# A change to a kernel

A Trainium2 kernel in raw Bass. Each change is traced through the code before it is run; then its result is given, and at the end why.

## The inputs

From the reference program:

~~~python
D_MODEL = 1024
BATCH = 1
SEQ = 1024
DEPTH = 1
SSM_WIDTH = 512
SSM_GROUP = 16
SSM_GROUPS = SSM_WIDTH // SSM_GROUP
SSM_STATE = 64
ATT_HEADS = 8
ATT_HEAD_DIM = 64
ATT_WIDTH = ATT_HEADS * ATT_HEAD_DIM
KV_LATENT = 128
IDX_HEADS = 4
IDX_HEAD_DIM = 64
TOPK_MAX = 256
Q_BLOCK = 128
FFN_HIDDEN = ((-(-8 * D_MODEL // 3) + 255) // 256) * 256
IN_SIZES = (SSM_WIDTH, ATT_WIDTH, KV_LATENT, IDX_HEADS * IDX_HEAD_DIM, IDX_HEAD_DIM, IDX_HEADS, D_MODEL, D_MODEL)
D_IN = sum(IN_SIZES)
EPS = 1e-6
D_A = 512
D_B = 512
N_HEADS = 8
HEAD_DIM = 64
D_C = N_HEADS * HEAD_DIM
CONV_WIDTH = 31
CHUNK = 128
N_GROUPS_B = 4
GROUP_DIM_B = D_B // N_GROUPS_B
N_BRANCHES = 3
SPLIT_SIZES = (N_BRANCHES * D_MODEL, 2 * D_A, D_A, 2 * D_B, D_B, D_C, D_C, D_C, D_C, N_HEADS)
N_IN = N_BRANCHES * D_MODEL + 3 * D_A + 3 * D_B + 4 * D_C + N_HEADS
_first_inputs = second_inputs
_narrow_inputs = second_inputs
_drawn_inputs = setup_inputs
def setup_inputs(seed=0):
    out = dict(first_inputs(seed))
    for name, value in second_inputs(seed + 1).items():
        if name != "x":
            out[name + "_2"] = value
    return out
def setup_inputs(seed=0):
    import zlib
    import numpy as np
    out = dict(_drawn_inputs(seed))
    spreads = {}
    factors = {'norm1_g': 4.098,
     'ssm_a_re': 64.0,
     'ssm_a_im': 42.072,
     'ssm_log_dt': 48.152,
     'ssm_b_re': 58.04,
     'ssm_b_im': 63.072,
     'ssm_c_re': 59.2,
     'ssm_c_im': 58.544,
     'b_ssm_glu': 8.0,
     'kv_norm_g': 7.339,
     'idx_k_norm_g': 8.0,
     'q_norm_g_2': 2.845,
     'k_norm_g_2': 2.746}
    for name, (base, spread) in spreads.items():
        noise = np.random.default_rng([zlib.crc32(name.encode()), seed]).standard_normal(out[name].shape)
        drawn = base * np.exp(spread * noise) if base else spread * noise
        out[name] = jnp.asarray(drawn.astype(out[name].dtype))
    for name, factor in factors.items():
        out[name] = (out[name] * factor).astype(out[name].dtype)
    return out
~~~

## The kernel

This version passes the check below. Parts that the changes do not touch are left out, as marked.

~~~python
import math
from contextlib import ExitStack
# ... lines 3 to 8 stand in the diff
ACT = mybir.ActivationFunctionType
AX = mybir.AxisListType
ds = bass.ds
P = 128
SEQ = 1024
D = 1024
KD = D // P
TT = SEQ // P
HALF = 512
EPS = 1e-6
NEG = -1e30
# ... lines 20 to 25 left out
HEADS, HD = 8, 64
LAT = 128
IDX_HEADS = 4
TOPK = 256
FFN = 2816
FT = FFN // P
IN_XS, IN_Q, IN_GA, IN_GB = 0, 512, 1476, 2500
KI_TILE = 7
D_A = 512
# ... lines 35 to 37 left out
W2_Q, W2_K, W2_V, W2_CZ, W2_F = 6144, 6656, 7168, 7680, 8192
# ... lines 39 to 44 left out
SLOTS, SLOT_CHUNKS = 4, 9
# ... lines 46 to 52 left out
def chained(eng, sem):
    state = {"n": 0, "base": 0}
    def step(ins):
        state["n"] += 1
        ins.then_inc(sem, 1)
        eng.wait_ge(sem, state["base"] + state["n"])
    def enter(i, per):
        state["start"] = state["n"]
        state["base"] = i * per
        state["per"] = per
    def leave(times):
        assert state["n"] - state["start"] == state["per"], state
        state["n"] = state["start"] + state["per"] * times
        state["base"] = 0
    step.enter, step.leave = enter, leave
    return step
def weight_plan():
    one, alone = (1, 1, 1, 1), (1, 2, 3, 4)
    stages = [("mod1", 4, one, 0, alone), ("xs", 1, one, 4, alone),
              ("in2", 2, one, 4, alone), ("ssm_out", 4, (1, 2, 1, 2), 6, (1, 3, 4, 6)),
              ("att_out", 4, one, 4, alone), ("w_out", 2, one, 4, alone), ("ffn_up", 11, one, 4, alone),
              ("ffn_down", 8, one, 1, one), ("a_in", 2, one, 4, alone), ("a_z", 1, one, 4, alone),
# ... lines 75 to 84 stand in the diff
PLAN = weight_plan()
def out_tile_plan():
    counts = [("x_t", 8), ("norm1", 1), ("xs", 4), ("in2", 8), ("c_norm", 1), ("ki_norm", 1), ("idx", 24),
# ... lines 88 to 94 stand in the diff
        n += k
    return plan
TILE = out_tile_plan()
# ... lines 98 to 105 left out
FULL_TILES = TOPK // P
def mask_at(qt):
    return P * qt * (qt + 1) // 2
OUT_OF_REACH = -3.0e38
# ... lines 110 to 112 left out
def build_program(nc, x, c, w_mod, b_mod, norm1_g, w_in, ssm_a_re, ssm_a_im, ssm_log_dt, ssm_b_re, ssm_b_im,
# ... lines 114 to 117 left out
    ctx = ExitStack()
    with ctx:
        def sb(name, shape, dt=F32):
            return ctx.enter_context(nc.sbuf_tensor(name, shape, dt))
        def sem(name):
            return ctx.enter_context(nc.semaphore(name))
        arena = sb("arena", [P, 198 * 256])
        w_ukT_buf, w_uv_buf = sb("w_ukT", [P, 4, P]), sb("w_uv_sb", [P, HEADS * HD])
        def at(kib, *shape):
            n = math.prod(shape)
            flat = arena[:, int(kib * 256):int(kib * 256) + n]
            names = "abcde"[:len(shape)]
            if len(shape) == 1:
                return flat
            sizes = {k: v for k, v in zip(names, shape)}
            return flat.rearrange(f"p ({' '.join(names)}) -> p {' '.join(names)}", **sizes)
        uT = at(0, KD, SEQ)
        ring = at(32, SLOTS, SLOT_CHUNKS, P)
        hT = at(50, KD, SEQ)
# ... lines 137 to 161 left out
        masks = at(164, mask_at(TT))
# ... lines 163 to 172 left out
        attT = at(114, 4, SEQ)
# ... lines 174 to 202 stand in the diff
        cz_s = at(131, 4, SEQ)
# ... lines 204 to 209 stand in the diff
        modT = sb("modT", [P, 48])
        gain1 = sb("gain1", [P, KD])
        cond = sb("cond", [P, KD])
# ... lines 213 to 215 left out
        w_idxT = sb("w_idxT", [P, TT, IDX_HEADS])
        decay_q = sb("decay_q", [P, TT, HEADS])
# ... lines 218 to 224 stand in the diff
        row_sum, row_inv = sb("row_sum", [P, 4]), sb("row_inv", [P, 4])
        def vec(name, k=0):
            if name in A_ROWS:
                r = A_ROWS[name]
            elif name in B_ROWS:
                r = P + B_ROWS[name]
            else:
                r = P + HEAD_ROWS[name]
            return vecT[:, r + k:r + k + 1]
        psT = ctx.enter_context(nc.psum_tensor("psT", [P, 4, HALF], F32))
        psX = ctx.enter_context(nc.psum_tensor("psX", [P, 4, HALF], F32))
        def pair(n):
            return psT[:, 2 * (n % 2):2 * (n % 2) + 2, :].rearrange("p a b -> p (a b)")
        def logits_pair(a):
            return psT[:, 2 * (a % 2):2 * (a % 2) + 2, :].rearrange("p a b -> p (a b)")
        def probs_of(a):
            return probs[a % 4] if a < HEADS * TT else probs2[a % 4]
# ... lines 242 to 247 stand in the diff
        slot_used = sem("slot_used")
        tile_ready = sem("tile_ready")
        tile_out = sem("tile_out")
# ... lines 251 to 272 left out
        idx_masked, masks_ready = sem("idx_masked"), sem("masks_ready")
        stage_free, merged_done = sem("stage_free"), sem("merged_done")
        logits_ready, max_ready, exp_ready, probs_ready = (
            sem("logits_ready"), sem("max_ready"), sem("exp_ready"), sem("probs_ready"))
        pt_ready, pt_out, ov_ready, ov_out = sem("pt_ready"), sem("pt_out"), sem("ov_ready"), sem("ov_out")
        x_back, h_ready, hid_ready, u2_ready = sem("x_back"), sem("h_ready"), sem("hid_ready"), sem("u2_ready")
        x2_ready, hn_ready = sem("x2_ready"), sem("hn_ready")
        down_used, bias_set, merged_free, scaled_free, silu_free = (
            sem("down_used"), sem("bias_set"), sem("merged_free"), sem("scaled_free"), sem("silu_free"))
        x2_spilled, x2_back, w2_in, f_in = sem("x2_spilled"), sem("x2_back"), sem("w2_in"), sem("f_in")
        glu_done, conv_done, centred, ln_done, a_done = (
            sem("glu_done"), sem("conv_done"), sem("centred"), sem("ln_done"), sem("a_done"))
# ... lines 285 to 295 stand in the diff
            for t in range(TT):
                sp.dma_start(x_rows[:, t, :], x[0, t * P:(t + 1) * P, :]).then_inc(x_in[t], 16)
            def columns(w, first, chunks=KD, row=0):
# ... lines 299 to 306 left out
                    sp.wait_ge(tile_ready, TILE[name] + p["tiles"] * i + p["done"][s])
            def stream(name, load):
                p = PLAN[name]
                for s in range(SLOTS):
                    if p["before"]:
                        wait_slot_free(p["before"], s, PLAN[p["before"]]["groups"] - 1)
                    load(s, 0)
                if p["groups"] > 1:
                    with sp.Fori(1, p["groups"]) as i:
                        for s in range(SLOTS):
                            wait_slot_free(name, s, i - 1)
                            load(s, i)
            def consecutive(w, first_column):
                def load(s, i):
                    sp.dma_start(ring[:, s, 0:KD, :], columns(w, first_column + P * (SLOTS * i + s)))\
                        .then_inc(slot_in[s], 16)
                return load
# ... lines 324 to 365 left out
            def att_out_load(s, i):
# ... lines 367 to 369 left out
                else:
                    sp.dma_start(ring[:, s, 0:KD, :], columns(wi, IN_GB + P * m)).then_inc(slot_in[s], 16)
            def ffn_up_load(s, i):
                w = (w_ffn_gate, w_ffn_up)[s % 2][0]
                sp.dma_start(ring[:, s, 0:KD, :], columns(w, P * (2 * i + s // 2))).then_inc(slot_in[s], 16)
            def ffn_down_load(s, i):
# ... lines 376 to 381 stand in the diff
                    return
                turn = 2 * i + s // 2
                first = isinstance(i, int) and turn == 0
                if first:
                    sp.wait_ge(g_ready, 4)
                for k in range(SLOTS):
                    if not first:
                        sp.wait_ge(slot_used, 2 * KD + SLOTS * (turn - 1) + k + 1)
                    sp.dma_start(mod_w[:, k], columns(wm, P * (2 * KD + SLOTS * turn + k))).then_inc(mod_in[k], 16)
            stream("ssm_out", ssm_out_and_mod_load)
            stream("att_out", att_out_load)
# ... lines 393 to 398 stand in the diff
            def a_in_load(s, i):
# ... lines 400 to 410 stand in the diff
            stream("b_v", consecutive(w2, W2_BUV + D_A))
            sp.wait_ge(small_out, 37)
            sp.dma_start(w_f, w2[:, W2_F:W2_F + HEADS].rearrange("(k p) n -> p k n", p=P)).then_inc(f_in, 16)
# ... lines 414 to 420 stand in the diff
                else:
# ... lines 422 to 430 stand in the diff
                sp.wait_ge(tile_out, TILE["w_out2"] + t + 1)
                sp.dma_start(out[0, 2 * P * j:2 * P * (j + 1), HALF * i:HALF * (i + 1)].rearrange("(b p) n -> p b n", p=P),
# ... lines 433 to 436 left out
        def _(pool):
# ... lines 438 to 441 left out
            pool.affine_select(out=ident[:, :], in_=ident[:, :], compare_op=ALU.not_equal, fill=1.0, base=0,
                               pattern=[[-1, P]], channel_multiplier=1).then_inc(consts_set, 1)
# ... lines 444 to 465 left out
            pool.wait_ge(u_ready, KD)
            pool.memset(Dm[:, :, :], 0.0).then_inc(d_zeroed, 1)
            pool.wait_ge(scanned, 1)
            pool.wait_ge(d_zeroed, 1)
            pool.memset(arena[:, 164 * 256:164 * 256 + mask_at(FULL_TILES)], 0.0).then_inc(idx_masked, 1)
            pool.wait_ge(idx_masked, 1)
            for qt in range(TT):
                own = masks[:, mask_at(qt) + P * qt:mask_at(qt) + P * (qt + 1)]
                if qt >= FULL_TILES:
                    pool.wait_ge(idx_summed, qt - FULL_TILES + 1)
                pool.wait_ge(idx_masked, qt + 1)
                pool.affine_select(out=own, in_=own, compare_op=ALU.is_ge, base=0, pattern=[[-1, P]],
                                   fill=NEG if qt < FULL_TILES else OUT_OF_REACH, channel_multiplier=1)\
# ... lines 479 to 482 left out
            with pool.Fori(0, PLAN["ssm_out"]["groups"]) as i:
                step.enter(i, 2)
                for half in range(2):
# ... lines 486 to 489 left out
                    pool.tensor_tensor(merged[:, ds(m, 1), :], stage[:, 0:1], stage[:, 2:3], ALU.mult)\
# ... lines 491 to 496 stand in the diff
            pool.wait_ge(rows_set, 1)
# ... lines 498 to 517 stand in the diff
            rows = lambda v: v.rearrange("o (r n) -> (o r) n", n=P)
            flat = lambda v: v.rearrange("(r n) -> r n", n=P)
# ... lines 520 to 570 left out
            def square_tiles(name, src, buf, count, rows_=P, after=None):
                for f in range(count):
                    if f >= 2:
                        act.wait_ge(sq_used, SQ_USED[name] + f - 1)
                    if after:
                        act.wait_ge(after[0], after[1] + f + 1)
                    act.activation(buf[0:rows_, f % 2], src[0:rows_, f], ACT.Square).then_inc(sq_ready, 1)
# ... lines 578 to 694 left out
            def scaled_tiles(name, buf, per_group, gate):
                with act.Fori(0, PLAN[name]["groups"]) as i:
                    for k in range(per_group):
# ... lines 698 to 700 left out
                        act.activation(buf[:, k % 2], pair(n), ACT.Copy).then_inc(tile_out, 1)
            act.wait_ge(merged_done, KD)
# ... lines 703 to 709 stand in the diff
                    act.wait_ge(tile_ready, n + 1 + 4 * i)
                    if k % 2 == 0:
                        act.wait_ge(silu_free, 2 * i + k // 2 + 1)
                        act.activation(ffn_s[:, k // 2], pair(n), ACT.Silu).then_inc(tile_out, 1)
# ... lines 714 to 717 left out
            act.wait_ge(hid_ready, FT)
            for m in range(KD):
                n = TILE["ffn_down"] + m
# ... lines 721 to 731 stand in the diff
                    if k % 2 == 0:
                        act.wait_ge(glu_done, 2 * i + k // 2 + 1)
                    act.activation(stage2[:, k], pair(TILE["a_in"] + k), ACT.Sigmoid if k % 2 else ACT.Copy)\
# ... lines 735 to 740 left out
            plain_tiles("a_z", silu_az, ACT.Silu)
            plain_tiles("b_u", bT, ACT.Copy)
            act.wait_ge(glu_done, 2 + 4)
            plain_tiles("b_z", silu_bz, ACT.Silu)
            for j in range(4):
                n = TILE["b_v"] + j
                act.wait_ge(tile_ready, n + 1)
                for b in range(2):
# ... lines 749 to 755 stand in the diff
            act.wait_ge(v_summed, TT)
# ... lines 757 to 762 stand in the diff
            for m in range(4):
                act.wait_ge(ln_done, m + 1)
                act.activation(aT[:, m], aT[:, m], ACT.Silu, bias=vec("conv_norm_b_2", m)).then_inc(a_silu, 1)
# ... lines 766 to 773 left out
            plain_tiles("c_qk", qT, ACT.Copy)
            plain_tiles("c_qk", kT, ACT.Copy, first=4)
# ... lines 776 to 787 left out
            plain_tiles("c_v", v_c.rearrange("p (j b) n -> p j (b n)", b=2), ACT.Copy)
# ... lines 789 to 793 left out
            act.activation(f_abs[0:HEADS], f_pre[0:HEADS], ACT.Abs).then_inc(f_step, 1)
            act.wait_ge(f_step, 1)
            act.activation(f_abs[0:HEADS], f_abs[0:HEADS], ACT.Exp, scale=-1.0).then_inc(f_step, 1)
            act.wait_ge(f_step, 2)
            act.activation(f_log[0:HEADS], f_abs[0:HEADS], ACT.Ln, bias=1.0).then_inc(f_step, 1)
# ... lines 799 to 816 stand in the diff
# ... lines 817 to 819 left out
            act.wait_ge(q_ready, 8)
            side = lambda h: slice(HD * (h % 2), HD * (h % 2) + HD)
            attention(HEADS * TT, lambda h, qt: qT[side(h), h // 2, qt * P:(qt + 1) * P], side, addend)
            plain_tiles("c_z", cz_s, ACT.Silu)
# ... lines 824 to 827 left out
                    act.wait_ge(tile_ready, TILE["merge2"] + part + 1 + 6 * i)
# ... lines 829 to 835 left out
                    act.wait_ge(tile_ready, TILE["merge2"] + part + 1 + 6 * i)
                    act.activation(gate_s[:, part], pair(TILE["merge2"] + part), ACT.Copy).then_inc(tile_out, 1)
# ... lines 838 to 846 left out
        def _(dve):
# ... lines 848 to 944 left out
            def normed(dst, src, gain, rinv, r=slice(0, P)):
                return dve.scalar_tensor_tensor(dst, src, gain, rinv, ALU.mult, ALU.mult)
# ... lines 947 to 1065 left out
            with dve.Fori(0, PLAN["att_out"]["groups"]) as i:
                step.enter(i, 2)
                for half in range(2):
                    dve.wait_ge(tile_out, TILE["att_out"] + 2 * half + 2 + 4 * i)
                    s0, s1 = stage[:, 2 * half:2 * half + 1], stage[:, 2 * half + 1:2 * half + 2]
                    step(dve.tensor_tensor(s0, s0, s1, ALU.mult))
                    m = merged[:, ds(2 * i + half, 1), :]
                    dve.tensor_tensor(m, m, s0, ALU.add).then_inc(merged_free, 1)
# ... lines 1074 to 1083 stand in the diff
            dve.sem_inc(scaled_free, 2)
            dve.wait_ge(x_back, 16)
# ... lines 1086 to 1097 stand in the diff
                    dve.wait_ge(tile_out, TILE["ffn_up"] + 2 * half + 2 + 4 * i)
                    m = hidden[:, ds(2 * i + half, 1), :]
# ... lines 1100 to 1114 stand in the diff
                dve.wait_ge(tile_out, TILE["a_in"] + 2 * m + 2)
                k = 2 * (m % 2)
                dve.tensor_tensor(conv_in[:, m, PAD:], stage2[:, k], stage2[:, k + 1], ALU.mult).then_inc(glu_done, 1)
# ... lines 1118 to 1129 left out
            dve.wait_ge(tile_out, TILE["b_z"] + 4)
# ... lines 1131 to 1133 left out
            dve.wait_ge(tile_out, TILE["b_v"] + 4)
# ... lines 1135 to 1172 left out
                dve.wait_ge(tile_out, TILE["c_z"] + m + 1)
# ... lines 1174 to 1178 left out
                dve.wait_ge(tile_out, TILE["merge2"] + 6 + 6 * i)
# ... lines 1180 to 1188 left out
        def _(pe):
# ... lines 1190 to 1219 left out
            def arrived(name, s, i):
                p = PLAN[name]
                pe.wait_ge(slot_in[s], p["landed"][s] + p["per"][s] * (i + 1))
            def tile(n, parts, signal=True):
                for h in range(2):
                    for k, (w, a) in enumerate(parts):
                        ins = pe.matmul(pair(n)[:, h * HALF:(h + 1) * HALF], w, a[:, h * HALF:(h + 1) * HALF],
                                        start=k == 0, stop=k == len(parts) - 1)
                return ins
# ... lines 1229 to 1404 left out
            with pe.Fori(0, PLAN["att_out"]["groups"]) as i:
                for s in range(SLOTS):
# ... lines 1407 to 1409 left out
                    src, count = (uT, KD) if s % 2 else (attT, 4)
                    tile(n, [(ring[:, s, k, :], src[:, k]) for k in range(count)]).then_inc(tile_ready, 1)
            def tiles_of(name, src):
                with pe.Fori(0, PLAN[name]["groups"]) as i:
                    for s in range(SLOTS):
                        n = TILE[name] + s
                        arrived(name, s, i)
                        pe.wait_ge(tile_out, n - 1 + SLOTS * i)
                        tile(n, [(ring[:, s, k, :], src[:, k]) for k in range(KD)]).then_inc(tile_ready, 1)
# ... lines 1419 to 1426 stand in the diff
                    i = 2 * i2 + twice
                    n = TILE["ffn_down"] + twice
# ... lines 1429 to 1441 left out
            sums("norm4", squares3, KD, ones[:, :])
            pe.wait_ge(w2_in, 32)
# ... lines 1444 to 1463 stand in the diff
            pe.wait_ge(tile_out, n - 1)
            pe.wait_ge(conv_done, 1)
            tile(n, [(ones[:, :], aT[:, m]) for m in range(4)]).then_inc(tile_ready, 1)
# ... lines 1467 to 1469 left out
            for g_ in range(4):
                n = TILE["b_mix"] + g_
                pe.wait_ge(tile_out, n - 1)
                for t in range(TT):
# ... lines 1474 to 1480 stand in the diff
                pe.wait_ge(sq_ready, SQUARE[name] + 1)
                tile(n, [(head_ones[:, :], squares5[:, k % 2])]).then_inc(tile_ready, 1)
# ... lines 1483 to 1529 stand in the diff
                for j in range(4):
                    n = TILE["w_out2"] + 4 * i + j
                    pe.wait_ge(tile_out, n - 1)
                    for b in range(2):
                        t = 2 * j + b
                        bank = psT[:, 2 * (n % 2) + b, :]
# ... lines 1536 to 1541 stand in the diff
                    ins.then_inc(tile_ready, 1)
# ... lines 1543 to 1561 left out
~~~

## The check

Each version is built for the chip and then run in the instruction-level simulator with its race detector on. The run must end, and the outputs must be finite and agree with the reference within bounds. A version can fail by a data race, a semaphore race, a deadlock, NaN or inf, wrong values, a read of memory that it has not written, or a refusal by the build. The simulator fills memory that was never written with NaN and refuses most reads of bytes that still belong to an earlier tile.

## Change 1, to the kernel above

~~~diff
--- before.py
+++ after.py
@@ -3,6 +3,7 @@
 import concourse.bass as bass
 from concourse import mybir
 F32 = mybir.dt.float32
+F32R = mybir.dt.float32r
 BF16 = mybir.dt.bfloat16
 I32 = mybir.dt.int32
 ALU = mybir.AluOpType
@@ -75,10 +76,13 @@
               ("b_u", 1, one, 4, alone), ("b_z", 1, one, 4, alone), ("b_v", 1, one, 4, (4, 4, 4, 4)),
               ("c_qk", 2, one, 4, alone), ("c_v", 1, one, 4, (4, 4, 4, 4)), ("c_z", 1, one, 4, alone),
               ("merge2", 8, (2, 2, 2, 3), 6, (4, 4, 4, 6)), ("w_out2", 2, one, 4, (4, 4, 4, 4))]
-    plan, landed, before = {}, [0] * SLOTS, None
+    splits = dict(ffn_up=4, a_in=4, a_z=4, b_u=4, b_z=4, b_v=4, c_qk=4, c_v=4, c_z=4, merge2=3)
+    plan, landed, before, split = {}, [0] * SLOTS, None, 0
     for name, groups, loads, tiles, done in stages:
         per = [16 * n for n in loads]
-        plan[name] = dict(groups=groups, landed=list(landed), per=per, tiles=tiles, done=done, before=before)
+        plan[name] = dict(groups=groups, landed=list(landed), per=per, tiles=tiles, done=done, before=before,
+                          split=split, splits=splits.get(name, 0))
+        split += splits.get(name, 0) * groups
         landed = [a + p * groups for a, p in zip(landed, per)]
         before = name
     return plan
@@ -88,7 +92,7 @@
               ("ssm_out", 24), ("q_lat", 8), ("att_v", 4), ("att_out", 16), ("w_out", 8),
               ("norm2", 1), ("ffn_up", 44), ("ffn_down", 8), ("norm3", 1), ("norm4", 1), ("a_in", 8), ("a_z", 4),
               ("b_u", 4), ("b_z", 4), ("b_v", 4), ("a_mean", 1), ("a_var", 1), ("b_mix", 4), ("c_qk", 8), ("q_norm0", 1), ("q_norm1", 1), ("q_norm2", 1), ("q_norm3", 1), ("k_norm0", 1), ("k_norm1", 1), ("k_norm2", 1), ("k_norm3", 1), ("c_v", 4),
-              ("forget", 1), ("decay", 8), ("c_z", 4), ("merge2", 48), ("w_out2", 8)]
+              ("forget", 1), ("c_z", 4), ("merge2", 48), ("w_out2", 8)]
     plan, n = {}, 0
     for name, k in counts:
         plan[name] = n
@@ -174,29 +178,33 @@
         merged = at(82, KD, SEQ)
         stage = at(130, 4, SEQ)
         mod_w = at(146, SLOTS, KD, P)
-        squares2, rinv2 = at(138, 2, SEQ), at(146, SEQ)
-        hidden = at(82, FT, SEQ)
+        squares2, rinv2 = at(170, 2, SEQ), at(178, SEQ)
+        hidden = at(50, FT, SEQ)
+        u_raw2 = at(82, KD, SEQ)
+        h2T = at(138, KD, SEQ)
         ffn_s = at(170, 2, SEQ)
         squares3, rinv3 = at(82, 2, SEQ), at(90, SEQ)
+        u_raw3 = at(94, KD, SEQ)
         conv_in = at(82, 4, PAD + SEQ)
         aT = at(99, 4, SEQ)
         silu_az = at(115, 4, SEQ)
         mean, squares4, rinv4 = at(131, SEQ), at(135, 2, SEQ), at(143, SEQ)
-        stage2 = at(182, 4, SEQ)
+        stage2 = at(131, 4, SEQ)
+        square_out = at(180, D_A)
         bT = at(147, 4, SEQ)
         v_mix = at(163, TT, D_A)
-        silu_bz = at(182, 4, SEQ)
+        silu_bz = at(131, 4, SEQ)
         w_s_rows = at(179, 4, P)
         w_sT, bias_s = w_ukT_buf, w_uv_buf
         mix_s = at(135, 2, SEQ)
         qT = at(82, 4, SEQ)
         kT = at(115, 4, SEQ)
         v_c = at(163, TT, HEADS * HD)
-        rinv_qk = [at(139, SEQ), at(190, SEQ)]
+        rinv_qk = [at(139, SEQ), at(143, SEQ)]
         squares5 = at(131, 2, SEQ)
         w_f = at(179, KD, HEADS)
         f_pre, f_abs, f_log, decay8 = (at(182 + 4 * k, SEQ) for k in range(4))
-        decay_k = at(50, HEADS, SEQ)
+        decay_k = at(41, 2, SEQ)
         probs2 = [at(131 + 4 * k, SEQ) for k in range(4)]
         probsT2 = at(182, 2, TT, P)
         added = at(190, 2, SEQ)
@@ -204,6 +212,19 @@
         merged2 = at(115, KD, SEQ)
         gate_s = at(163, 6, SEQ)
         out_s = at(187, 2, 2, HALF)
+        arena_base = nc.lookup_mls(arena).memorylocations[0].addr
+        def parts_at(name, kib, *shape, dt=F32R):
+            return nc.alloc_sbuf_tensor_at(name, [P, *shape], dt, offset=arena_base + int(kib * 1024))
+        ring_whole = parts_at("ring_whole", 32, SLOTS, SLOT_CHUNKS, P, dt=F32)
+        u2_whole = parts_at("u2_whole", 82, KD, SEQ, dt=F32)
+        u3_whole = parts_at("u3_whole", 94, KD, SEQ, dt=F32)
+        u_hi = parts_at("u_hi", 0, KD, SEQ)
+        u2_lo, u3_lo = parts_at("u2_lo", 138, KD, SEQ), parts_at("u3_lo", 50, KD, SEQ)
+        w_lo = parts_at("w_lo", 32, SLOTS, SLOT_CHUNKS, P)
+        w_hi = parts_at("w_hi", 182, SLOTS, KD, P)
+        w_hi_end = parts_at("w_hi_end", 190, 2, KD, P)
+        w_f_hi = ctx.enter_context(nc.sbuf_tensor("w_f_hi", [P, KD, HEADS], F32R))
+        w_f_lo = ctx.enter_context(nc.sbuf_tensor("w_f_lo", [P, KD, HEADS], F32R))
         ident, ones, head_ones = sb("ident", [P, P]), sb("ones", [P, P]), sb("head_ones", [P, P])
         causal = sb("causal", [P, P])
         vecT = sb("vecT", [P, P + B_COUNT + C_COUNT])
@@ -218,7 +239,6 @@
         v_sum = sb("v_sum", [P, 2 * TT])
         q_gain = sb("q_gain", [P, 1])
         b_f = sb("b_f", [HEADS, 1])
-        head_rows = at(143, HEADS, P)
         cnt = sb("cnt", [P, 6, IDX_TILES])
         bits = sb("bits", [P, 5, IDX_TILES], I32)
         row_max, row_neg = sb("row_max", [P, 4]), sb("row_neg", [P, 4])
@@ -242,6 +262,7 @@
         def probsT_of(a):
             return (probsT if a < HEADS * TT else probsT2)[:, a % 2]
         x_spill = nc.dram_tensor("x_spill", (P, KD * SEQ), F32, kind="Internal").ap()
+        decay_rows = nc.dram_tensor("decay_rows", (HEADS, SEQ), F32, kind="Internal").ap()
         xs_spill = nc.dram_tensor("xs_spill", (SSM_W, SEQ), F32, kind="Internal").ap()
         ys_spill = nc.dram_tensor("ys_spill", (SSM_W, SEQ), F32, kind="Internal").ap()
         slot_in = [sem(f"slot_in{s}") for s in range(SLOTS)]
@@ -285,11 +306,15 @@
         a_silu = sem("a_silu")
         ws_ready, v_summed, v_ready, mix_free, b_done = (
             sem("ws_ready"), sem("v_summed"), sem("v_ready"), sem("mix_free"), sem("b_done"))
-        q_ready, f_step, f_ready, decay_ready, rows_set = (
-            sem("q_ready"), sem("f_step"), sem("f_ready"), sem("decay_ready"), sem("rows_set"))
+        q_ready, f_step, f_ready, decay_stored, rows_set = (
+            sem("q_ready"), sem("f_step"), sem("f_ready"), sem("decay_stored"), sem("rows_set"))
         added_in, added_ready, c_done = sem("added_in"), sem("added_ready"), sem("c_done")
         gates_free, bias2_set, m2_done = sem("gates_free"), sem("bias2_set"), sem("m2_done")
         out_stored = [sem(f"out_stored{k}") for k in range(2)]
+        split_ready = sem("split_ready")
+        h_spilled, h_back, raw_ready, hi_ready, f_split = (
+            sem("h_spilled"), sem("h_back"), sem("raw_ready"), sem("hi_ready"), sem("f_split"))
+        decay_in = [sem(f"decay_in{k}") for k in range(2)]
         block = ctx.enter_context(nc.Block())
         @block.sync
         def _(sp):
@@ -376,6 +401,9 @@
                 sp.dma_start(ring[:, s, 0:DOWN_CHUNKS[s], :],
                              columns(w_ffn_down[0], P * i, DOWN_CHUNKS[s], P * sum(DOWN_CHUNKS[:s])))\
                     .then_inc(slot_in[s], 16)
+                if isinstance(i, int) and s == SLOTS - 1:
+                    sp.wait_ge(tile_ready, TILE["ffn_up"] + 4 * PLAN["ffn_up"]["groups"])
+                    sp.dma_start(h2T.rearrange("p a b -> p (a b)"), x_spill).then_inc(h_back, 16)
             def ssm_out_and_mod_load(s, i):
                 ssm_out_load(s, i)
                 if s % 2 == 0:
@@ -393,6 +421,8 @@
             sp.wait_ge(tile_ready, TILE["att_v"] + 4)
             sp.dma_start(hT.rearrange("p a b -> p (a b)"), x_spill).then_inc(x_back, 16)
             stream("w_out", consecutive(w_out[0], 0))
+            sp.wait_ge(h_ready, KD)
+            sp.dma_start(x_spill, hT.rearrange("p a b -> p (a b)")).then_inc(h_spilled, 16)
             stream("ffn_up", ffn_up_load)
             stream("ffn_down", ffn_down_load)
             w2 = w_in_2[0]
@@ -400,11 +430,10 @@
                 sp.dma_start(ring[:, s, 0:KD, :], columns(w2, W2_AIN + D_A * (s % 2) + P * (2 * i + s // 2)))\
                     .then_inc(slot_in[s], 16)
             sp.wait_ge(x2_ready, KD)
+            sp.dma_start(x_spill, h2T.rearrange("p a b -> p (a b)")).then_inc(x2_spilled, 16)
             sp.dma_start(w_s_rows, w_s_2[0].rearrange("g t s -> t g s")).then_inc(w2_in, 16)
             sp.dma_start(bias_s[:, :], b_s_2[0].rearrange("g t -> (g t)").partition_broadcast(P)).then_inc(w2_in, 16)
             stream("a_in", a_in_load)
-            sp.wait_ge(hn_ready, KD)
-            sp.dma_start(x_spill, hT.rearrange("p a b -> p (a b)")).then_inc(x2_spilled, 16)
             stream("a_z", consecutive(w2, W2_AZ))
             stream("b_u", consecutive(w2, W2_BUV))
             stream("b_z", consecutive(w2, W2_BZ))
@@ -414,7 +443,19 @@
             sp.dma_start(b_f[:, :], b_f_2.rearrange("o h -> h o")).then_inc(f_in, 16)
             stream("c_qk", consecutive(w2, W2_Q))
             stream("c_v", consecutive(w2, W2_V))
-            stream("c_z", consecutive(w2, W2_CZ))
+            sp.wait_ge(f_ready, 1)
+            sp.dma_start(decay_rows, decay8[0:HEADS, :]).then_inc(decay_stored, 16)
+            sp.wait_ge(decay_stored, 16)
+            sp.wait_ge(tile_ready, TILE["c_v"] + 4)
+            for h in range(HEADS):
+                if h >= 2:
+                    sp.wait_ge(added_in, TT * (h - 1))
+                sp.dma_start(decay_k[:, h % 2], decay_rows[h, :].partition_broadcast(P)).then_inc(decay_in[h % 2], 16)
+            def c_z_load(s, i):
+                if s == 2:
+                    sp.wait_ge(added_in, HEADS * TT)
+                consecutive(w2, W2_CZ)(s, i)
+            stream("c_z", c_z_load)
             def merge2_load(s, i):
                 if s < 3:
                     sp.dma_start(ring[:, s, 0:KD, :], columns(w2, W2_GATE + D * s + P * i)).then_inc(slot_in[s], 16)
@@ -422,9 +463,9 @@
                     sp.dma_start(ring[:, s, 0:4, :], columns(w_a_2[0], P * i, 4)).then_inc(slot_in[s], 16)
                     sp.dma_start(ring[:, s, 4:8, :], columns(w_b_2[0], P * i, 4)).then_inc(slot_in[s], 16)
                 sp.dma_start(ring[:, s, 8:9, :], columns(w_c_2[0], P * i, 1, P * s)).then_inc(slot_in[s], 16)
-            sp.wait_ge(max_ready, 2 * HEADS * TT)
+            stream("merge2", merge2_load)
+            sp.wait_ge(tile_ready, TILE["merge2"] + 6 * (PLAN["merge2"]["groups"] - 1) + 3)
             sp.dma_start(hT.rearrange("p a b -> p (a b)"), x_spill).then_inc(x2_back, 16)
-            stream("merge2", merge2_load)
             stream("w_out2", consecutive(w_out_2[0], 0))
             for t in range(8):
                 i, j = divmod(t, 4)
@@ -491,6 +532,32 @@
                         .then_inc(stage_free, 1)
                     pool.wait_ge(stage_free, m + 2)
                 step.leave(PLAN["ssm_out"]["groups"])
+            pool.wait_ge(stage_free, KD + 1)
+            every_one = ones[:, :].unsqueeze(1).broadcast_to([P, KD, P])
+            def split(name, s, i, used, buf=None):
+                high = w_hi[:, s] if buf is None else w_hi_end[:, buf]
+                p = PLAN[name]
+                pool.wait_ge(slot_in[s], p["landed"][s] + p["per"][s] * (i + 1))
+                pool.wait_ge(tile_ready, used)
+                step(pool.tensor_tensor(high, ring_whole[:, s, 0:KD, :], every_one, ALU.mult))
+                step(pool.tensor_tensor(w_lo[:, s, 0:KD, :], ring_whole[:, s, 0:KD, :], high.bitcast(F32), ALU.subtract))
+                pool.sem_inc(split_ready, 1)
+            def split_groups(name, first_used, start=0):
+                groups = PLAN[name]["groups"]
+                if start == 0:
+                    for s in range(SLOTS):
+                        split(name, s, 0, first_used(s))
+                if groups > 1:
+                    with pool.Fori(1, groups) as i:
+                        step.enter(i - 1, 2 * SLOTS)
+                        for s in range(SLOTS):
+                            split(name, s, i, TILE[name] + s + 1 + SLOTS * (i - 1))
+                        step.leave(groups - 1)
+            def after(name):
+                return lambda s: TILE[name] + SLOTS * (PLAN[name]["groups"] - 1) + s + 1
+            split_groups("ffn_up", lambda s: TILE["att_out"] + 16)
+            for s in range(SLOTS):
+                split("a_in", s, 0, after("ffn_up")(s))
             pool.wait_ge(hn_ready, KD)
             pool.memset(conv_in[:, :, 0:PAD], 0.0).then_inc(rows_set, 1)
             pool.wait_ge(small_out, 37)
@@ -498,20 +565,36 @@
             pool.affine_select(out=w_sT[:, :, :], in_=w_sT[:, :, :], compare_op=ALU.is_ge, fill=0.0, base=0,
                                pattern=[[0, 4], [1, P]], channel_multiplier=-1).then_inc(ws_ready, 1)
             pool.wait_ge(ws_ready, 1)
-            pool.wait_ge(a_done, 4)
-            step(pool.memset(head_rows[0:HEADS], 1.0))
-            pool.affine_select(out=head_rows[0:HEADS], in_=head_rows[0:HEADS], compare_op=ALU.is_equal, fill=0.0,
-                               base=0, pattern=[[1, HEADS], [0, P]], channel_multiplier=-1).then_inc(rows_set, 1)
+            split_groups("a_in", None, start=1)
+            split_groups("a_z", after("a_in"))
+            split_groups("b_u", after("a_z"))
+            split_groups("b_z", after("b_u"))
+            split_groups("b_v", after("b_z"))
+            split_groups("c_qk", lambda s: TILE["b_v"] + 4)
+            pool.wait_ge(f_in, 32)
+            step(pool.tensor_copy(w_f_hi[:, :, :], w_f))
+            pool.tensor_tensor(w_f_lo[:, :, :], w_f, w_f_hi[:, :, :].bitcast(F32), ALU.subtract).then_inc(f_split, 1)
+            pool.wait_ge(f_split, 1)
+            split_groups("c_v", after("c_qk"))
             for a in range(HEADS * TT):
                 qt = a % TT
                 own = added[:, a % 2, P * qt:P * (qt + 1)]
                 pool.wait_ge(added_in, a + 1)
                 if a > 0:
                     pool.wait_ge(added_ready, a)
-                else:
-                    pool.wait_ge(rows_set, 2)
                 pool.affine_select(out=own, in_=own, compare_op=ALU.is_ge, fill=NEG, base=0, pattern=[[-1, P]],
                                    channel_multiplier=1).then_inc(added_ready, 1)
+            pool.wait_ge(added_ready, HEADS * TT)
+            pool.wait_ge(max_ready, 2 * HEADS * TT)
+            for s in range(SLOTS):
+                split("c_z", s, 0, TILE["c_z"] + s - 1 if s >= 2 else TILE["forget"] + 1, s % 2)
+            for s, used in enumerate((TILE["c_z"] + 3, TILE["c_z"] + 4, TILE["merge2"] + 1)):
+                split("merge2", s, 0, used, s % 2)
+            with pool.Fori(1, PLAN["merge2"]["groups"]) as i:
+                step.enter(i - 1, 2 * 3)
+                for s, used in enumerate((3, 2, 7)):
+                    split("merge2", s, i, TILE["merge2"] + used + 6 * (i - 1), s % 2)
+                step.leave(PLAN["merge2"]["groups"] - 1)
         @block.scalar
         def _(act):
             step = chained(act, act_step)
@@ -703,7 +786,11 @@
             scaled_tiles("w_out", stage, 4, 16)
             square_tiles("norm2", hT, squares2, KD, after=(h_ready, 0))
             std("norm2", rinv2, D)
-            act.wait_ge(u2_ready, 2)
+            for f in range(KD):
+                act.wait_ge(raw_ready, f + 1)
+                act.activation(u_hi[:, f], u2_whole[:, f], ACT.Identity, bias=modT[:, 24 + f:25 + f]).then_inc(hi_ready, 1)
+            act.wait_ge(u2_ready, KD)
+            act.wait_ge(h_spilled, 16)
             with act.Fori(0, PLAN["ffn_up"]["groups"]) as i:
                 for k in range(4):
                     n = TILE["ffn_up"] + k
@@ -721,11 +808,15 @@
                 act.wait_ge(tile_ready, n + 1)
                 act.wait_ge(scaled_free, m + 1 + SCALED["ffn_down"])
                 act.activation(ffn_s[:, m % 2], pair(n), ACT.Copy).then_inc(tile_out, 1)
-            square_tiles("norm3", hT, squares3, KD, after=(h_ready, KD))
+            square_tiles("norm3", h2T, squares3, KD, after=(h_ready, KD))
             std("norm3", rinv3, D)
-            square_tiles("norm4", hT, squares3, KD, after=(x2_ready, 0))
+            square_tiles("norm4", h2T, squares3, KD, after=(x2_ready, 0))
             std("norm4", rinv3, D)
+            for f in range(KD):
+                act.wait_ge(raw_ready, KD + f + 1)
+                act.activation(u_hi[:, f], u3_whole[:, f], ACT.Copy).then_inc(hi_ready, 1)
             small_bank(36, w_sT[:, :, :].rearrange("p a b -> p (a b)"), psX[:, 0, :])
+            act.wait_ge(x2_spilled, 16)
             with act.Fori(0, PLAN["a_in"]["groups"]) as i:
                 for k in range(4):
                     act.wait_ge(tile_ready, TILE["a_in"] + k + 1 + 4 * i)
@@ -749,7 +840,7 @@
                     t = 2 * j + b
                     if j > 0 or b > 0:
                         act.wait_ge(v_summed, t)
-                    act.activation(squares4[:, 0, 0:D_A], psT[:, 2 * (n % 2) + b, :], ACT.Square,
+                    act.activation(square_out, psT[:, 2 * (n % 2) + b, :], ACT.Square,
                                    accum_out=v_sum[:, t:t + 1]).then_inc(v_summed, 1)
                 act.activation(v_mix[:, 2 * j:2 * j + 2, :].rearrange("p a b -> p (a b)"), pair(n), ACT.Copy)\
                     .then_inc(tile_out, 1)
@@ -757,6 +848,7 @@
             act.activation(v_sum[:, TT:2 * TT], v_sum[:, 0:TT], ACT.Sqrt, bias=eps_t[:, 0:1], scale=1.0 / D_A)\
                 .then_inc(v_summed, 1)
             act.wait_ge(tile_ready, TILE["a_mean"] + 1)
+            act.wait_ge(v_ready, 1)
             act.activation(mean, pair(TILE["a_mean"]), ACT.Copy, scale=1.0 / D_A).then_inc(tile_out, 1)
             square_tiles("a_var", aT, squares4, 4, after=(centred, 0))
             std("a_var", rinv4, D_A)
@@ -799,18 +891,14 @@
             act.wait_ge(small_ready, 38)
             act.activation(decay_q[:, :, :].rearrange("p a b -> p (a b)"), psX[:, 1, 0:TT * HEADS], ACT.Copy)\
                 .then_inc(small_out, 1)
-            act.wait_ge(x2_spilled, 16)
-            for h in range(HEADS):
-                n = TILE["decay"] + h
-                act.wait_ge(tile_ready, n + 1)
-                act.activation(decay_k[:, h], pair(n), ACT.Copy).then_inc(tile_out, 1)
             act.wait_ge(small_out, 38)
-            act.wait_ge(tile_out, TILE["decay"] + HEADS)
             def add_for(a):
                 h, qt = divmod(a, TT)
                 if a >= 2:
                     act.wait_ge(max_ready, HEADS * TT + a - 1)
-                act.activation(added[:, a % 2, 0:P * (qt + 1)], decay_k[:, h, 0:P * (qt + 1)], ACT.Identity,
+                if qt == 0:
+                    act.wait_ge(decay_in[h % 2], 16 * (h // 2 + 1))
+                act.activation(added[:, a % 2, 0:P * (qt + 1)], decay_k[:, h % 2, 0:P * (qt + 1)], ACT.Identity,
                                bias=decay_q[:, qt, h:h + 1], scale=-1.0).then_inc(added_in, 1)
             def addend(a, h, qt):
                 if a == HEADS * TT:
@@ -1074,10 +1162,10 @@
                     dve.wait_ge(merged_free, 2 * i + half + 3)
                 step.leave(PLAN["att_out"]["groups"])
             dve.sem_inc(merged_done, KD)
-            def add_scaled(name, buf, gate, count):
+            def add_scaled(name, buf, gate, count, h=hT):
                 for m in range(count):
                     dve.wait_ge(tile_out, TILE[name] + m + 1)
-                    dve.scalar_tensor_tensor(hT[:, m], buf[:, m % 2], modT[:, gate + m:gate + m + 1], hT[:, m],
+                    dve.scalar_tensor_tensor(h[:, m], buf[:, m % 2], modT[:, gate + m:gate + m + 1], h[:, m],
                                              ALU.mult, ALU.add).then_inc(h_ready, 1)
                     dve.wait_ge(h_ready, m + 1 + (0 if name == "w_out" else KD))
                     dve.sem_inc(scaled_free, 1)
@@ -1086,12 +1174,20 @@
             add_scaled("w_out", stage, 16, KD)
             dve.wait_ge(tile_out, TILE["norm2"] + 1)
             step(dve.reciprocal(rinv2, rinv2))
+            def low_of_u2(f):
+                dve.wait_ge(hi_ready, f + 1)
+                dve.scalar_tensor_tensor(u2_lo[:, f], u2_whole[:, f], modT[:, 24 + f:25 + f], u_hi[:, f].bitcast(F32),
+                                         ALU.add, ALU.subtract).then_inc(u2_ready, 1)
+            def low_of_u3(f):
+                dve.wait_ge(hi_ready, KD + f + 1)
+                dve.tensor_tensor(u3_lo[:, f], u3_whole[:, f], u_hi[:, f].bitcast(F32), ALU.subtract).then_inc(hn_ready, 1)
             g = vecT[:, A_ROWS["norm2_g"]:A_ROWS["norm2_g"] + KD]
             step(dve.scalar_tensor_tensor(gain1[:, :], modT[:, 32:40], 1.0, g, ALU.add, ALU.mult))
             for f in range(KD):
-                step(normed(uT[:, f], hT[:, f], gain1[:, f:f + 1], rinv2))
-            for f in range(KD):
-                dve.tensor_scalar(uT[:, f], uT[:, f], modT[:, 24 + f:25 + f], None, ALU.add).then_inc(u2_ready, 1)
+                normed(u_raw2[:, f], hT[:, f], gain1[:, f:f + 1], rinv2).then_inc(raw_ready, 1)
+                if f >= 1:
+                    low_of_u2(f - 1)
+            low_of_u2(KD - 1)
             dve.sem_inc(silu_free, 2)
             with dve.Fori(0, PLAN["ffn_up"]["groups"]) as i:
                 for half in range(2):
@@ -1100,15 +1196,19 @@
                     dve.tensor_tensor(m, m, ffn_s[:, half:half + 1], ALU.mult).then_inc(hid_ready, 1)
                     dve.wait_ge(hid_ready, 2 * i + half + 1)
                     dve.sem_inc(silu_free, 1)
-            add_scaled("ffn_down", ffn_s, 40, KD)
+            dve.wait_ge(h_back, 16)
+            add_scaled("ffn_down", ffn_s, 40, KD, h2T)
             dve.wait_ge(tile_out, TILE["norm3"] + 1)
             step(dve.reciprocal(rinv3, rinv3))
             for f in range(KD):
-                normed(hT[:, f], hT[:, f], vec("final_g", f), rinv3).then_inc(x2_ready, 1)
+                normed(h2T[:, f], h2T[:, f], vec("final_g", f), rinv3).then_inc(x2_ready, 1)
             dve.wait_ge(tile_out, TILE["norm4"] + 1)
             step(dve.reciprocal(rinv3, rinv3))
             for f in range(KD):
-                normed(uT[:, f], hT[:, f], vec("norm_g_2", f), rinv3).then_inc(hn_ready, 1)
+                normed(u_raw3[:, f], h2T[:, f], vec("norm_g_2", f), rinv3).then_inc(raw_ready, 1)
+                if f >= 1:
+                    low_of_u3(f - 1)
+            low_of_u3(KD - 1)
             dve.wait_ge(rows_set, 1)
             dve.sem_inc(glu_done, 2)
             for m in range(4):
@@ -1419,8 +1519,30 @@
             pe.wait_ge(merged_done, KD)
             tiles_of("w_out", merged)
             sums("norm2", squares2, KD, ones[:, :])
-            pe.wait_ge(u2_ready, KD)
-            tiles_of("ffn_up", uT)
+            def split_tile(n, weights, lows, u_lo, wait=None):
+                for k in range(KD):
+                    if wait:
+                        pe.wait_ge(wait, k + 1)
+                    for h in range(2):
+                        bank, cols = pair(n)[:, h * HALF:(h + 1) * HALF], slice(h * HALF, (h + 1) * HALF)
+                        pe.matmul(bank, weights[:, k, :], u_hi[:, k, cols], start=k == 0, stop=False)
+                        pe.matmul(bank, weights[:, k, :], u_lo[:, k, cols], start=False, stop=False)
+                        ins = pe.matmul(bank, lows[:, k, :], u_hi[:, k, cols], start=False, stop=k == KD - 1)
+                return ins
+            def split_tiles_of(name, u_lo, ready=None, end=False):
+                def one(s, i, wait=None):
+                    n = TILE[name] + s
+                    pe.wait_ge(split_ready, PLAN[name]["split"] + s + 1 + SLOTS * i)
+                    pe.wait_ge(tile_out, n - 1 + SLOTS * i)
+                    high = w_hi_end[:, s % 2] if end else w_hi[:, s]
+                    split_tile(n, high, w_lo[:, s], u_lo, wait).then_inc(tile_ready, 1)
+                for s in range(SLOTS):
+                    one(s, 0, ready if s == 0 else None)
+                if PLAN[name]["groups"] > 1:
+                    with pe.Fori(1, PLAN[name]["groups"]) as i:
+                        for s in range(SLOTS):
+                            one(s, i)
+            split_tiles_of("ffn_up", u2_lo, u2_ready)
             pe.wait_ge(hid_ready, FT)
             with pe.Fori(0, PLAN["ffn_down"]["groups"] // 2) as i2:
                 for twice in range(2):
@@ -1444,20 +1566,21 @@
             for g_ in range(4):
                 ins = pe.transpose(psX[:, 0, g_ * P:(g_ + 1) * P], w_s_rows[:, g_, :], ident[:, :])
             ins.then_inc(small_ready, 1)
-            pe.wait_ge(hn_ready, KD)
-            for name in ("a_in", "a_z", "b_u", "b_z"):
-                tiles_of(name, uT)
+            split_tiles_of("a_in", u3_lo, hn_ready)
+            for name in ("a_z", "b_u", "b_z"):
+                split_tiles_of(name, u3_lo)
             def by_tokens(name):
-                for s in range(SLOTS):
-                    arrived(name, s, 0)
+                pe.wait_ge(split_ready, PLAN[name]["split"] + SLOTS)
                 for j in range(4):
                     n = TILE[name] + j
                     pe.wait_ge(tile_out, n - 1)
                     for b in range(2):
                         t = 2 * j + b
+                        bank, cols = psT[:, 2 * (n % 2) + b, :].rearrange("p (a b) -> p a b", a=SLOTS), slice(t * P, (t + 1) * P)
                         for k in range(KD):
-                            ins = pe.matmul(psT[:, 2 * (n % 2) + b, :].rearrange("p (a b) -> p a b", a=SLOTS),
-                                            uT[:, k, t * P:(t + 1) * P], ring[:, :, k, :], start=k == 0, stop=k == KD - 1)
+                            pe.matmul(bank, u_hi[:, k, cols], w_hi[:, :, k, :], start=k == 0, stop=False)
+                            pe.matmul(bank, u_hi[:, k, cols], w_lo[:, :, k, :], start=False, stop=False)
+                            ins = pe.matmul(bank, u3_lo[:, k, cols], w_hi[:, :, k, :], start=False, stop=k == KD - 1)
                     ins.then_inc(tile_ready, 1)
             by_tokens("b_v")
             n = TILE["a_mean"]
@@ -1474,7 +1597,7 @@
                     ins = pe.matmul(pair(n)[:, t * P:(t + 1) * P], v_mix[:, t, g_ * P:(g_ + 1) * P], w_sT[:, g_, :],
                                     start=True, stop=True)
                 ins.then_inc(tile_ready, 1)
-            tiles_of("c_qk", uT)
+            split_tiles_of("c_qk", u3_lo)
             for k, name in enumerate(QK_NORMS):
                 n = TILE[name]
                 pe.wait_ge(tile_out, n - 1)
@@ -1483,47 +1606,46 @@
             by_tokens("c_v")
             n = TILE["forget"]
             pe.wait_ge(tile_out, n - 1)
-            pe.wait_ge(f_in, 32)
+            pe.wait_ge(f_split, 1)
             for half in range(2):
                 for k in range(KD):
-                    ins = pe.matmul(pair(n)[0:HEADS, half * HALF:(half + 1) * HALF], w_f[:, k, :],
-                                    uT[:, k, half * HALF:(half + 1) * HALF], start=k == 0, stop=k == KD - 1)
+                    bank, cols = pair(n)[0:HEADS, half * HALF:(half + 1) * HALF], slice(half * HALF, (half + 1) * HALF)
+                    pe.matmul(bank, w_f_hi[:, k, :], u_hi[:, k, cols], start=k == 0, stop=False)
+                    pe.matmul(bank, w_f_hi[:, k, :], u3_lo[:, k, cols], start=False, stop=False)
+                    ins = pe.matmul(bank, w_f_lo[:, k, :], u_hi[:, k, cols], start=False, stop=k == KD - 1)
             ins.then_inc(tile_ready, 1)
             pe.wait_ge(f_ready, 1)
             for t in range(TT):
                 ins = pe.transpose(psX[:, 1, t * HEADS:(t + 1) * HEADS], decay8[0:HEADS, t * P:(t + 1) * P],
                                    ident[0:HEADS, 0:HEADS])
             ins.then_inc(small_ready, 1)
-            pe.wait_ge(rows_set, 2)
-            for h in range(HEADS):
-                n = TILE["decay"] + h
-                pe.wait_ge(tile_out, n - 1)
-                tile(n, [(head_rows[0:HEADS, h, :], decay8[0:HEADS])]).then_inc(tile_ready, 1)
-            pe.wait_ge(tile_out, TILE["decay"] + HEADS)
+            pe.wait_ge(tile_out, TILE["forget"] + 1)
             pe.wait_ge(small_out, 38)
             pe.wait_ge(q_ready, 8)
             side = lambda h: slice(HD * (h % 2), HD * (h % 2) + HD)
             attention(HEADS * TT, lambda h, qt: qT[side(h), h // 2, qt * P:(qt + 1) * P], lambda h: kT[side(h), h // 2],
                       lambda h, kt: v_c[:, kt, h * HD:(h + 1) * HD], side)
             pe.wait_ge(max_ready, 2 * HEADS * TT)
-            tiles_of("c_z", uT)
+            split_tiles_of("c_z", u3_lo, end=True)
             pe.wait_ge(c_done, 4)
             with pe.Fori(0, PLAN["merge2"]["groups"]) as i:
                 for part in range(6):
                     n = TILE["merge2"] + part
-                    if part < 4:
+                    if part < 3:
+                        pe.wait_ge(split_ready, PLAN["merge2"]["split"] + part + 1 + 3 * i)
+                    elif part == 3:
                         arrived("merge2", part, i)
                     pe.wait_ge(tile_out, n - 1 + 6 * i)
                     if part < 3:
-                        parts = [(ring[:, part, k, :], uT[:, k]) for k in range(KD)]
-                    elif part == 3:
+                        split_tile(n, w_hi_end[:, part % 2], w_lo[:, part], u3_lo).then_inc(tile_ready, 1)
+                        continue
+                    if part == 3:
                         parts = [(ring[:, k, KD, :], qT[:, k]) for k in range(4)]
                     else:
                         src = (aT, bT)[part - 4]
                         parts = [(ring[:, 3, 4 * (part - 4) + k, :], src[:, k]) for k in range(4)]
                     tile(n, parts).then_inc(tile_ready, 1)
             pe.wait_ge(m2_done, KD)
-            pe.wait_ge(x2_back, 16)
             for i in range(PLAN["w_out2"]["groups"]):
                 for s in range(SLOTS):
                     arrived("w_out2", s, i)
@@ -1536,6 +1658,8 @@
                         for k in range(KD):
                             pe.matmul(bank.rearrange("p (a b) -> p a b", a=SLOTS), merged2[:, k, t * P:(t + 1) * P],
                                       ring[:, :, k, :], start=k == 0, stop=False)
+                        if i == 0 and t == 0:
+                            pe.wait_ge(x2_back, 16)
                         for q in range(SLOTS):
                             ins = pe.matmul(bank[:, q * P:(q + 1) * P], hT[:, SLOTS * i + q, t * P:(t + 1) * P],
                                             ident[:, :], start=False, stop=q == SLOTS - 1)
~~~

### Trace

1. Hunks in order, no judgement.
- `F32R`; `weight_plan` gains `split`/`splits`; the `decay` tiles (8) leave the tile plan.
- Arena: squares2/rinv2 to 170/178, hidden to 50, u_raw2 82, h2T 138, u_raw3 94, stage2 and silu_bz to 131, square_out 180, rinv_qk[1] to 143, decay_k to 41 (two slots).
- Aliases by `alloc_sbuf_tensor_at`: u_hi 0, u2_lo 138, u3_lo 50, w_lo and ring_whole 32, w_hi 182, w_hi_end 190; new w_f_hi and w_f_lo. head_rows goes.
- DRAM `decay_rows`; semaphores split_ready, h_spilled, h_back, raw_ready, hi_ready, f_split, decay_stored, decay_in.
- SP: spills and returns of h, decay broadcasts, c_z gating, x2_back after merge2.
- Pool: weight splitting. ACT: high parts, waits. DVE: low parts. PE: three-product matmuls; the head_rows matmuls go.

2. Split offsets. ffn_up has 11 groups of 4, so 0..43; a_in starts at 44 (8), a_z 52, b_u 56, b_z 60, b_v 64, c_qk 68 (8), c_v 76, c_z 80, merge2 84 (24). ffn_down adds none. Pool issues these in that order: `a_in` group 0, then `split_groups("a_in", None, start=1)`, and so on. PE's `PLAN[name]["split"] + s + 1 + SLOTS * i` matches, as does `part + 1 + 3 * i` for merge2. `sem_inc` follows two `step` calls that each wait for completion. `step.enter(i - 1, 2 * SLOTS)` with `leave(groups - 1)` gives the per-trip count 8; merge2 gives 6. Counts agree.

3. Can Pool overwrite w_hi while PE reads it? For ffn_up slot s, trip i, it waits `TILE + s + 1 + 4 * (i - 1)`, the previous tile of that slot. a_in group 0 waits ffn_up's last tile of the slot; c_qk waits b_v + 4, needed because by_tokens reads all slots. c_v waits c_qk + 4 + s + 1. The in-place w_lo is reloaded only after `wait_slot_free`. Closed by the `used` argument.

4. w_hi_end has two buffers. c_z s=2 waits c_z + 1 (tile 0 done), s=3 c_z + 2. merge2 s=0 waits c_z + 3, s=1 c_z + 4, s=2 merge2 + 1. Trip i: s=0 waits 3 (part 2 of i-1), s=1 waits 2, s=2 waits 7 + 6(i-1) = 1 + 6i, part 0 of this trip. Last trip i=7: 45, 44, 49. PE signals part 0 without needing part 2, so no cycle. Chunk 8 of a ring slot holds w_c and is untouched, since w_lo is written only in `0:KD`.

5. Does w_hi (182..198) meet others? f_pre..decay8 also take 182..198, but ACT fills f_pre from the forget tile, which PE issues after c_v; the Trainium skill states that matmuls complete in program order. square_out ends at 182, rinv2 ends at 182, rinv_qk[1] moved off 190. w_hi_end shares 190..198 with added; Pool waits `max_ready, 2 * HEADS * TT` first. out_s (187..195) comes with w_out2, after merge2's products.

6. hT and hidden (50..138). SP spills hT after `h_ready, KD`; ACT waits `u2_ready, KD` and `h_spilled, 16` before the ffn_up loop, so hidden cannot overwrite hT early, nor u_raw2 (82..114) before its last low part. Does h_back read x_spill before the spill lands? SP itself does not wait h_spilled, but it waits all 44 ffn_up tiles, and PE's third tile needs a tile_out from ACT after h_spilled. Ordered. The destination 138..170 is u2_lo, read last by those tiles. DVE waits `h_back, 16`. The later write of x_spill waits `x2_ready, KD`, which follows h_back.

7. squares3 (82..90) lies in hidden. norm3's squares wait h_ready from KD + 1 only, yet ACT has first waited for all eight ffn_down tiles in its copy loop, so PE has finished with hidden. u_raw3 (94..126) and u3_lo (50..82) come later still.

8. hi/lo exchange. DVE: normed f, then low of f-1 waits `hi_ready, f`; ACT waits raw_ready f+1. DVE runs one ahead, so no cycle. Norm4 uses KD + f + 1 on both. u2_lo is (raw + bias) - hi and ACT's hi is the rounded raw + bias: consistent. u_hi's bytes were last read by att_out, then by ffn_up for the second use. low_of_u3 reads a value ACT wrote after the DVE write, so the same-engine hazard is covered by the wait.

9. stage2 at 131..147 overlaps h2T. ACT waits `x2_spilled, 16`, and a_in tiles come only after `hn_ready, KD` through split_tile's per-k wait. conv_in's end (about 98.5) overlaps u3_whole; Pool waits hn_ready and DVE waits `rows_set, 1`. silu_bz on the same bytes follows `glu_done, 2 + 4`.

10. mean (131) against silu_bz: the added `act.wait_ge(v_ready, 1)` orders it if DVE's gating with silu_bz precedes v_ready. DVE's b_z wait stands before its b_v wait; the products and the v_ready increment are in left-out lines. v_ready needs v_summed's last step, which ACT issues just before this wait, so no cycle appears in the printed lines. squares4 (135..143) is written later; square_out no longer touches it. square_out over w_s_rows: the transposes precede a_in on PE.

11. Decay. decay8 (194..198) is stored after f_ready, then broadcast; decay_in[0] must reach 16 before the first add_for. added[1] overlaps decay8 and is written after that, and after `small_out, 38` closes the transpose. Head h=2 waits `added_in, 8`, h=7 waits 48: the previous head in that slot is finished. decay_in counts 16 per visit, `16 * (h // 2 + 1)`, one DMA in flight per semaphore. decay_k 41..49 lies on ring slots 2 and 3: SP waits c_v + 4 before writing, and c_z slot 2 waits `added_in, 64`. Slot 3 follows on the same queue.

12. Deadlock over SP's order? Decay broadcasts wait for added_in, which needs ACT, Pool and the second attention, none needing c_z. Pool has split c_v before its added loop. x2_back waits merge2 + 45; its destination 50..82 is u3_lo, read last by part 2 of trip 7, exactly that tile. PE waits x2_back inside w_out2, after the merged2 products.

13. PSUM. Parity: eight tiles removed keeps `n % 2`. split_tile interleaves two halves, but they are two banks, so each `start` clears only its own bank, as the Trainium skill says of the zero region. by_tokens and forget start once per bank. Both operands of each new matmul are F32R; GpSimd touches only SBUF, so its lack of PSUM access is not hit. Every F32R byte has a rounding producer (Pool, ACT or DVE) before use.

14. Space: two 256-byte tensors join; the total cannot be formed from printed lines. Removed waits (`rows_set, 2`, decay tile_out) go with their producers.

15. Weighing: no printed line yields a fault. The riskiest access is the mean write over silu_bz, closed by `act.wait_ge(v_ready, 1)` subject to unseen DVE lines; next is h_back, closed through ACT's h_spilled wait. Remaining risk lies in the alias addresses and the left-out buffers. The forecast is a pass.

Verdict before the run: it passes the check (chance of passing: 77 in 100).

### Result

The version read memory that it had not written, or went out of bounds.

~~~text
RuntimeError: Attempt to read data for sbuf tensor ring_whole_49 (id: 10) accessed memory that's potentially conflicting with
  - arena (line 125, 
~~~

## Trying a fix

The message says that a read through `ring_whole` touches bytes conflicting with `arena`; it is cut after "line 125". The SP queue fills the ring slots through `ring`, a view of `arena` at 32 KiB. Change 1 places a second tensor on those bytes by its line `ring_whole = parts_at("ring_whole", 32, ...)`, and nothing writes through it. Pool's `split` then reads `ring_whole[:, s, 0:KD, :]`, so the bytes still belong to `arena`. The slip recurs: DVE writes `u_raw2` and `u_raw3`, but ACT and DVE read `u2_whole` and `u3_whole`. The F32R tensors differ, being read only after writes under their own names. A repair must read these F32 bytes through the tensor that wrote them. Binding the three names to the `arena` views covers every reader at once; F32 needs no second tensor.

~~~diff
--- before.py
+++ after.py
@@ -216,7 +216,5 @@
         def parts_at(name, kib, *shape, dt=F32R):
             return nc.alloc_sbuf_tensor_at(name, [P, *shape], dt, offset=arena_base + int(kib * 1024))
-        ring_whole = parts_at("ring_whole", 32, SLOTS, SLOT_CHUNKS, P, dt=F32)
-        u2_whole = parts_at("u2_whole", 82, KD, SEQ, dt=F32)
-        u3_whole = parts_at("u3_whole", 94, KD, SEQ, dt=F32)
+        ring_whole, u2_whole, u3_whole = ring, u_raw2, u_raw3
         u_hi = parts_at("u_hi", 0, KD, SEQ)
         u2_lo, u3_lo = parts_at("u2_lo", 138, KD, SEQ), parts_at("u3_lo", 50, KD, SEQ)
~~~

The three views have the offsets, shapes and dtype of the removed tensors, so every index stays valid and each F32 read now names its writer, `arena`. No count, wait or space total changes. The risk left is that the first refusal hid a later fault: in-place writes of `w_lo` followed by new loads through `arena`, the F32R matmuls, or an order that rests on left-out lines. The alias fault should be gone; a pass is somewhat likelier than not. Chance of passing: 66 in 100.

The patched version was refused by the build.

~~~text
DOES NOT COMPILE: (TensorTensor: I-989)Source Kernel "kernel:"File "kernel.py",line 541 [INTERNAL_ERROR] [NCC_IBIR228] State buffer allocation failed: total size of tensors that need to be allocated in state buffer to execute I-989 exceeds state buffer per-partition capacity.
Total accessed bytes per partition: 237576
Tensor details:
arena: 202752 Bytes per Partition and total of: 25952256 Bytes in SB
w_hi_53: 16384 Bytes per Partition and total of: 2097152 Bytes in SB
w_lo_52: 18432 Bytes per Partition and total of: 2359296 Bytes in SB
SB partition size: 229376
[cut]
~~~

### A second try, on top of the first

The first try fell short: the build stopped it before simulation, so its ownership cause stays untested. The message counts whole tensors per instruction: `arena` 202752, `w_hi` 16384 and `w_lo` 18432 make at least 237568 bytes against 229376. `split`'s subtract now reads `ring` from `arena`. The same slip waits in ACT's `u_hi` writes: `arena` plus 32768 is 235520. Writing a whole-block `u2_whole` from `hT` would also be 235520. A repair therefore needs small tensors that are both written and read under their own names. Rebinding `ring` to `ring_whole` moves its loads too, and a PE matmul on `arena` data counts 221184. One 4096-byte tensor per column block lets DVE's `normed` write from `arena` at about 206848, while the readers leave `arena` out.

~~~diff
--- before.py
+++ after.py
@@ -216,5 +216,8 @@
         def parts_at(name, kib, *shape, dt=F32R):
             return nc.alloc_sbuf_tensor_at(name, [P, *shape], dt, offset=arena_base + int(kib * 1024))
-        ring_whole, u2_whole, u3_whole = ring, u_raw2, u_raw3
+        ring_whole = parts_at("ring_whole", 32, SLOTS, SLOT_CHUNKS, P, dt=F32)
+        ring = ring_whole[:, :, :, :]
+        u2_whole = [parts_at(f"u2_whole{f}", 82 + 4 * f, SEQ, dt=F32)[:, :] for f in range(KD)]
+        u3_whole = [parts_at(f"u3_whole{f}", 94 + 4 * f, SEQ, dt=F32)[:, :] for f in range(KD)]
         u_hi = parts_at("u_hi", 0, KD, SEQ)
         u2_lo, u3_lo = parts_at("u2_lo", 138, KD, SEQ), parts_at("u3_lo", 50, KD, SEQ)
@@ -787,5 +790,5 @@
             for f in range(KD):
                 act.wait_ge(raw_ready, f + 1)
-                act.activation(u_hi[:, f], u2_whole[:, f], ACT.Identity, bias=modT[:, 24 + f:25 + f]).then_inc(hi_ready, 1)
+                act.activation(u_hi[:, f], u2_whole[f], ACT.Identity, bias=modT[:, 24 + f:25 + f]).then_inc(hi_ready, 1)
             act.wait_ge(u2_ready, KD)
             act.wait_ge(h_spilled, 16)
@@ -813,5 +816,5 @@
             for f in range(KD):
                 act.wait_ge(raw_ready, KD + f + 1)
-                act.activation(u_hi[:, f], u3_whole[:, f], ACT.Copy).then_inc(hi_ready, 1)
+                act.activation(u_hi[:, f], u3_whole[f], ACT.Copy).then_inc(hi_ready, 1)
             small_bank(36, w_sT[:, :, :].rearrange("p a b -> p (a b)"), psX[:, 0, :])
             act.wait_ge(x2_spilled, 16)
@@ -1175,13 +1178,13 @@
             def low_of_u2(f):
                 dve.wait_ge(hi_ready, f + 1)
-                dve.scalar_tensor_tensor(u2_lo[:, f], u2_whole[:, f], modT[:, 24 + f:25 + f], u_hi[:, f].bitcast(F32),
+                dve.scalar_tensor_tensor(u2_lo[:, f], u2_whole[f], modT[:, 24 + f:25 + f], u_hi[:, f].bitcast(F32),
                                          ALU.add, ALU.subtract).then_inc(u2_ready, 1)
             def low_of_u3(f):
                 dve.wait_ge(hi_ready, KD + f + 1)
-                dve.tensor_tensor(u3_lo[:, f], u3_whole[:, f], u_hi[:, f].bitcast(F32), ALU.subtract).then_inc(hn_ready, 1)
+                dve.tensor_tensor(u3_lo[:, f], u3_whole[f], u_hi[:, f].bitcast(F32), ALU.subtract).then_inc(hn_ready, 1)
             g = vecT[:, A_ROWS["norm2_g"]:A_ROWS["norm2_g"] + KD]
             step(dve.scalar_tensor_tensor(gain1[:, :], modT[:, 32:40], 1.0, g, ALU.add, ALU.mult))
             for f in range(KD):
-                normed(u_raw2[:, f], hT[:, f], gain1[:, f:f + 1], rinv2).then_inc(raw_ready, 1)
+                normed(u2_whole[f], hT[:, f], gain1[:, f:f + 1], rinv2).then_inc(raw_ready, 1)
                 if f >= 1:
                     low_of_u2(f - 1)
@@ -1204,5 +1207,5 @@
             step(dve.reciprocal(rinv3, rinv3))
             for f in range(KD):
-                normed(u_raw3[:, f], h2T[:, f], vec("norm_g_2", f), rinv3).then_inc(raw_ready, 1)
+                normed(u3_whole[f], h2T[:, f], vec("norm_g_2", f), rinv3).then_inc(raw_ready, 1)
                 if f >= 1:
                     low_of_u3(f - 1)
~~~

Every split operand is now written and read through one tensor, and every printed instruction that mixes `arena` with another of them stays below 229376 bytes. Addresses, waits and counts are unchanged. The risks are a left-out line that fills ring bytes through `arena` and reads them through `ring`, a left-out instruction that joins `ring` with another large tensor, and an ownership rule coarser than bytes. A pass is somewhat likelier than not. Chance of passing: 62 in 100.

The patched version passed the check.

The pass confirms both rules: reads go through the tensor that wrote the bytes, and no instruction exceeds the build's sum. It tests no hunk alone. Addresses, data and waits stay as in the failing version, so only the check falls quiet (not run on a chip). No overlap is given up. "F32 needs no second tensor" is false under that sum, and so is the first try's "No count, wait or space total changes", since the total charged to `split` grew. "therefore needs small tensors" is too strong: the sum bounds only the total.

## Why change 1 failed

The deciding rule comes from the stated check and the first message: ownership goes by tensor, not by address. Before the change the ring's loads and PE's reads both went through `ring`, one view of `arena`, so writer and reader always shared a tensor.

The first try uncovered a second rule, from the build: each instruction is charged the whole per-partition size of every tensor that it touches, however small its slice and even where two tensors overlap.

In the failing version `arena_base + int(kib * 1024)` is already the address of the view, and the semaphore wait orders DMA before read. So by the code only the checker objects to this read, and the repair changes the name rather than the data; on a chip, not run.

The trace in hindsight. No step tested the aliases by name. Step 1 lists `ring_whole` among the "Aliases by `alloc_sbuf_tensor_at`" and leaves out `u2_whole` and `u3_whole`. Step 3 calls w_lo "in-place" without asking which tensor its source is, so an equal address passes for an equal tensor. Step 15 comes closest with "Remaining risk lies in the alias addresses", yet addresses were not the trouble. Its "no printed line yields a fault" is false, and the forecast of a pass falls with it. Searching the print for a write to `ring_whole` finds none.

Step 14 counts only the tensors that join the kernel; the sum of whole tensors within one instruction, which refused the first try, is a separate limit and can be formed from printed lines for `split`.

Step 4's last trip is miscounted: at i=7 the addend is 6 * 6 = 36, so the waits are offsets 39, 38 and 43, not 45, 44 and 49. Its ordering conclusion survives.

Step 8 is true but incomplete: `low_of_u3` reads both `u3_whole`, whose bytes DVE wrote through `u_raw3`, and ACT's `u_hi`. The wait on `hi_ready` does order it, but the name mismatch went unseen.

To carry over. When a change lays a second tensor over existing SBUF by address, check for every read of those bytes, through either tensor, that the same tensor wrote them last; a correct address and a correct semaphore do not satisfy this checker. Then add up the whole per-partition sizes of all SBUF tensors that each instruction touches, since the build limits that sum.
